# A change to a kernel

A Trainium2 kernel in raw Bass. Each change is traced through the code before it is run; then its result is given, and at the end why.

## The inputs

From the reference program:

~~~python
D_MODEL = 1024
BATCH = 1
SEQ = 2048
DEPTH = 1
CTX_LEN = 256
GRID_W = 64
D_MIX = D_MODEL
CHUNK = 128
EPS = 1e-6
RET_HEADS = 4
RET_WIDTH = D_MIX // 2
RET_DK = RET_WIDTH // RET_HEADS
RET_DV = RET_WIDTH // RET_HEADS
ROPE_BASE = 10000.0
SSD_WIDTH = D_MIX - RET_WIDTH
SSD_HEADDIM = 64
SSD_HEADS = SSD_WIDTH // SSD_HEADDIM
SSD_GROUPS = 2
SSD_HPG = SSD_HEADS // SSD_GROUPS
SSD_STATE = 128
SSD_CONV = 5
SSD_CONV_CH = SSD_WIDTH + 2 * SSD_GROUPS * SSD_STATE
D_PROJ = 4 * RET_WIDTH + SSD_WIDTH + SSD_CONV_CH + 2 * SSD_HEADS
MOE_GROUPS = 4
EXPERTS_PER_GROUP = 8
N_EXPERTS = MOE_GROUPS * EXPERTS_PER_GROUP
TOP_K = 2
D_EXPERT = D_MODEL // 2
MOE_BLOCK = 128
kernel_name = "hybrid_retention_ssd_hmoe_prefix_dit"
~~~

The reference program's inputs, by name, type and shape:

~~~text
x: float32 [1, 2048, 1024]
c: float32 [1, 1024]
ctx: float32 [1, 256, 1024]
c_ctx: float32 [1024]
w_mod: float32 [1, 1024, 6144]
b_mod: float32 [1, 6144]
norm_pre_mix: float32 [1, 1024]
norm_post_mix: float32 [1, 1024]
norm_pre_ffn: float32 [1, 1024]
norm_post_ffn: float32 [1, 1024]
w_in: float32 [1, 1024, 3600]
w_out: float32 [1, 1024, 1024]
ret_decay_f: float32 [1, 4]
ret_decay_b: float32 [1, 4]
ret_gn_w: float32 [1, 512]
ssd_conv_w: float32 [1, 5, 1024]
ssd_conv_b: float32 [1, 1024]
ssd_dt_bias_f: float32 [1, 8]
ssd_dt_bias_b: float32 [1, 8]
ssd_a_log_f: float32 [1, 8]
ssd_a_log_b: float32 [1, 8]
ssd_d: float32 [1, 8]
ssd_norm_w: float32 [1, 512]
moe_w_rg: float32 [1, 1024, 4]
moe_b_rg: float32 [1, 4]
moe_w_re: float32 [1, 4, 1024, 8]
moe_b_re: float32 [1, 4, 8]
moe_w_gate: float32 [1, 32, 1024, 512]
moe_w_up: float32 [1, 32, 1024, 512]
moe_w_down: float32 [1, 32, 512, 1024]
~~~

## The kernel

This version passes the check below. Parts that the changes do not touch are left out, as marked.

~~~python
from contextlib import ExitStack
import numpy as np
import concourse.bass as bass
from concourse import mybir
F32 = mybir.dt.float32
I32 = mybir.dt.int32
F32R = mybir.dt.float32r
U32 = mybir.dt.uint32
ALU = mybir.AluOpType
ACT = mybir.ActivationFunctionType
AX = mybir.AxisListType.X
P = 128
D = 1024
KD = D // P
SEQ = 2048
CTX = 256
NT = (SEQ + CTX) // P
NCT = CTX // P
NL = SEQ // P
RH = 4
RW = 512
SH = 8
SP_ = 64
# ... lines 24 to 37 left out
    def __init__(self, sem, per=1, credit=0):
        self.sem, self.per, self.credit = sem, per, credit
    def at(self, turn, n=None):
        return turn * self.per + (self.credit + (self.per if n is None else n))
class Landing:
    def __init__(self, sems, dmas=1, credit=0):
        self.sems, self.dmas, self.credit = sems, dmas, credit
    def sem(self, slot):
        return self.sems[slot]
    def at(self, use):
        return use * (16 * self.dmas) + (16 * self.dmas + self.credit)
class Kit:
# ... lines 50 to 56 left out
    def counter(self, name, per=1, credit=0):
        return Counter(self.semaphore(name), per, credit)
    def landing(self, name, slots=1, dmas=1, credit=0):
        return Landing([self.semaphore(f"{name}{s}") for s in range(slots)], dmas, credit)
# ... lines 61 to 64 left out
    def sb(self, name, shape, dt=F32, stack=None):
        return (stack or self.keep).enter_context(self.nc.sbuf_tensor(name, shape, dt))
# ... lines 67 to 72 left out
def globals_of(kit):
    return {
        "ident": kit.sb("ident", [P, P]),
        "csil": kit.sb("csil", [P, 2, KD]),
        "cols": kit.sb("cols", [P, 2, KD, 2]),
        "neghalf": kit.sb("neghalf", [P, 16]),
        "eps": kit.sb("eps", [P, 12]),
    }
def mixing_globals_of(kit, st):
# ... lines 82 to 88 stand in the diff
        "Dtot": kit.sb("Dtot", [P, 2, RH], stack=st),
        "sf": kit.sb("sf", [P, 2, 2, 512], stack=st),
    }
def routing_globals_of(kit):
    return {
        "tri": kit.sb("tri", [P, 5, P]),
        "mod": kit.sb("mod", [P, 4, D]),
        "wn": kit.sb("wn", [P, KD]),
        "slots": kit.sb("slots", [P, 2, NL], I32),
        "wtop": kit.sb("wtop", [P, 2, NL]),
# ... lines 99 to 101 left out
def tile_of(dram, t, lo=None, hi=None):
    v = dram[bass.ds(t, 1), :, :] if lo is None else dram[bass.ds(t, 1), :, lo:hi]
    return v.rearrange("o p f -> p (o f)")
def modulation(nc, kit, io, g, dram):
    NMOD = 4
    with ExitStack() as st:
# ... lines 108 to 115 left out
        both = kit.sb("both", [P, KD, P], stack=st)
# ... lines 117 to 132 left out
        def _(sp):
            for n, src in enumerate((io["c"].rearrange("a d -> (a d)"), io["c_ctx"])):
                sp.dma_start(ccol[:, n, :], src.rearrange("(k p) -> p k", p=P), allow_slow_non_contiguous=True).then_inc(c_in.sem(0), 16)
            sp.dma_start(ncol[:, :], io["norm_pre_mix"].rearrange("o (k p) -> p (o k)", p=P), allow_slow_non_contiguous=True).then_inc(n_in.sem(0), 16)
            sp.dma_start(g["ident"][:, :], io["ident"]).then_inc(n_in.sem(0), 16)
# ... lines 138 to 184 left out
                m = nc.tensor.transpose(colT[:, b // 4, b % 4], shift_scale[:, b * P:(b + 1) * P], g["ident"][:, :])
# ... lines 186 to 217 left out
def projection(nc, kit, io, g, dram):
    NGR = NT // 2
    HALF = KD * 512 // 2
    NB = 6
# ... lines 222 to 234 left out
    with ExitStack() as st:
# ... lines 236 to 243 left out
        tok = kit.sb("tok", [P, 2, 3 * 512], stack=st)
# ... lines 245 to 259 left out
        ssq = kit.counter("x_ssq", 2)
        rstd = kit.counter("x_rstd", 2)
# ... lines 262 to 333 left out
                        sp.dma_start(tile_of(dram["tok"], pair * 2 + j, first + lo, first + hi), tok[:, j, lo:hi]).then_inc(tok_out.sem(j), 16)
# ... lines 335 to 370 left out
        def _(act):
# ... lines 372 to 378 left out
            def modulate(t, s, j, ctx):
# ... lines 380 to 383 left out
                for k in range(KD):
                    m = nc.scalar.activation(hraw[:, k], xT[:, k], ACT.Identity,
                                             bias=g["cols"][:, 0, k, c:c + 1], scale=g["cols"][:, 1, k, c:c + 1])
# ... lines 387 to 424 left out
        def _(pe):
# ... lines 426 to 432 left out
                    m = nc.tensor.transpose(xT[:, k], xn[:, j, k * P:(k + 1) * P], g["ident"][:, :])
# ... lines 434 to 439 left out
            def products(t, p, turn, s, ctx, o):
                c, j = OUTS[p][o]
                bank = acc[:, o % NB]
# ... lines 443 to 476 left out
        def _(dve):
# ... lines 478 to 495 left out
            def turned(t, turn, j, n, o):
# ... lines 497 to 537 left out
def convolution(nc, kit, io, g, dram):
# ... lines 539 to 542 left out
    with ExitStack() as st:
# ... lines 544 to 549 left out
        bias = kit.sb("dt_bias", [P, 2, SH], stack=st)
# ... lines 551 to 558 left out
        lg = kit.sb("lg", [P, 2, RH], stack=st)
        dec = kit.sb("ret_decay", [P, 2, RH], stack=st)
# ... lines 561 to 563 left out
        nrow = kit.sb("nrow", [P, 3, D], stack=st)
        acc = kit.ps("dt_sums", [P, 2, 512], st)
        rows = kit.ps("mod_rows", [P, 2, 512], st)
        m_in = kit.landing("mod_small_in", dmas=4)
        wm_in = kit.landing("wmod_rest_in", 2)
        spread = kit.counter("c_lat_spread")
# ... lines 570 to 576 stand in the diff
        u_out = kit.landing("conv_out", 2, dmas=2, credit=32)
        padded = kit.counter("conv_padded", 6)
        tap = kit.counter("conv_tap", CONV, credit=CONV)
        silu = kit.counter("conv_silu", 1, credit=1)
        dstep = kit.counter("dt_step", 20)
# ... lines 582 to 586 left out
        def _(sp):
            for s in range(2):
                sp.sem_inc(u_out.sem(s), u_out.credit)
            one = small_in.sem(0)
            for k in range(CONV):
                sp.dma_start(cw[:, k], io["ssd_conv_w"][0, k, :].rearrange("(c p) -> p c", p=P), allow_slow_non_contiguous=True).then_inc(one, 16)
            sp.dma_start(cb[:], io["ssd_conv_b"].rearrange("o (c p) -> p (o c)", p=P), allow_slow_non_contiguous=True).then_inc(one, 16)
            for n, d in enumerate("fb"):
                sp.dma_start(bias[:, n], io[f"ssd_dt_bias_{d}"].to_broadcast([P, SH])).then_inc(one, 16)
                sp.dma_start(alog[:, n], io[f"ssd_a_log_{d}"].to_broadcast([P, SH])).then_inc(one, 16)
                sp.dma_start(dec[:, n], io[f"ret_decay_{d}"].to_broadcast([P, RH])).then_inc(one, 16)
# ... lines 598 to 604 stand in the diff
            sp.wait_ge(padded.sem, padded.at(0))
            def load(t, use, s):
                sp.wait_ge(tap.sem, tap.at(t - 2 + 1, 0))
                src = tile_of(dram["ch"], t)
                sp.dma_start(u[:, s, 2:2 + CTX], src[:, 0:CTX]).then_inc(u_in.sem(s), 16)
                sp.dma_start(u[:, s, LAT + 2:LAT + 2 + SEQ], src[:, CTX:CTX + SEQ]).then_inc(u_in.sem(s), 16)
            def store(t, use, s):
                sp.wait_ge(silu.sem, silu.at(t))
                dst = tile_of(dram["u"], t)
# ... lines 614 to 627 left out
        def _(pool):
# ... lines 629 to 631 left out
            pool.wait_ge(small_in.sem(0), small_in.at(0))
            pool.wait_ge(raw_in.sem(0), raw_in.at(0))
            for n, src in enumerate(("norm_post_mix", "norm_pre_ffn", "norm_post_ffn")):
                pool.dma_start(nrow[:, n, :], io[src].to_broadcast([P, D])).then_inc(m_in.sem(0), 16)
            pool.dma_start(bm[:], io["b_mod"][:, 4 * 512:].to_broadcast([P, NMOD * 512])).then_inc(m_in.sem(0), 16)
# ... lines 637 to 640 left out
            nc.gpsimd.tensor_scalar(nrow[:], nrow[:], float(D) ** 0.5, None, ALU.mult).then_inc(gained.sem, 1)
            pool.wait_ge(gained.sem, 1)
            done = 1
            for t in range(NMOD):
# ... lines 645 to 648 left out
                row, half = t // 2, slice(t % 2 * 512, (t % 2 + 1) * 512)
                part = g["mod"][:, row, half]
                nc.gpsimd.tensor_tensor(part, part, bm[:, t * 512:(t + 1) * 512], ALU.add).then_inc(gained.sem, 1)
# ... lines 652 to 666 left out
                    m = nc.tensor.matmul(acc[:, 0, t * 16:(t + 1) * 16], dtc[:, t * P:(t + 1) * P], g["ident"][0:32, n * 16:(n + 1) * 16], start=(n == 0), stop=(n == 1))
# ... lines 668 to 773 left out
def heads(v, n):
    return v.unsqueeze(2).to_broadcast([P, v.shape[1], n])
def tile_row(t4, t, k):
    return t4[:, bass.ds(t, 1), k, :].rearrange("p o h -> p (o h)")
def states(nc, kit, io, g, dram):
    TURNS = NT + NCT
    with ExitStack() as st:
        kv = kit.sb("s_kv", [P, 4, D], stack=st)
        uc = kit.sb("s_u", [P, 4, 6, P], stack=st)
        kd = kit.sb("s_kd", [P, 2, 512], stack=st)
        xw = kit.sb("s_xw", [P, 2, 512], stack=st)
        bt = kit.sb("s_bt", [P, 2, SG * P], stack=st)
        sb = kit.sb("s_sb", [P, 2, 2, 512], stack=st)
# ... lines 787 to 793 left out
        turned = kit.counter("s_transposed", 2, credit=8)
        bts = kit.counter("s_b_ready", 1, credit=2)
        kds = kit.counter("s_k_decayed", 1, credit=4)
        xws = kit.counter("s_x_weighted", 1, credit=2)
        dec_r = kit.counter("s_ret_decayed")
        dec = kit.counter("s_ssd_decayed")
        ups = kit.counter("s_update_ready", 1, credit=4)
        news = kit.counter("s_state_ready", 2, credit=4)
# ... lines 802 to 812 left out
        def _(sp):
            def load(t, ring, use, s, tile, back, state, stored):
                n = ring[1]
                sp.wait_ge(ups.sem, ups.at(t - 4))
                sp.wait_ge(kds.sem, kds.at(t - 4))
                sp.dma_start(kv[:, n], tile_of(dram["tok"], tile, 512, 3 * 512)).then_inc(kv_in.sem(n), 16)
                sp.wait_ge(turned.sem, turned.at(t - 4))
                sp.dma_start(uc[:, n], dram["u"][0:6, :, bass.ds(tile * P, P)].rearrange("c p t -> p c t")).then_inc(u_in.sem(n), 16)
# ... lines 821 to 831 left out
                                                heads(g["Dk"][:, int(back)], P), ALU.mult).then_inc(kds.sem, 1)
# ... lines 833 to 837 left out
        def _(pe):
            pe.sem_inc(turned.sem, turned.credit)
            pe.sem_inc(ups.sem, ups.credit)
            def body(t, ring, use, s, tile, back, state, stored):
# ... lines 842 to 844 left out
                    m = nc.tensor.transpose(xT[:, s, c * P:(c + 1) * P], uc[:, ring[1], c], g["ident"][:, :])
                m.then_inc(turned.sem, 1)
                pe.wait_ge(bts.sem, bts.at(t - 2))
                for c in range(SG):
                    m = nc.tensor.transpose(bT[:, s, c * P:(c + 1) * P], uc[:, ring[1], 4 + c], g["ident"][:, :])
                m.then_inc(turned.sem, 1)
                pe.wait_ge(kds.sem, kds.at(t))
                pe.wait_ge(news.sem, news.at(t - 2))
                for h in range(RH):
                    nc.tensor.matmul(up[:, s, 0, h * P:(h + 1) * P], kd[:, s, h * P:(h + 1) * P], kv[:, ring[1], 512 + h * P:512 + (h + 1) * P], start=True, stop=True)
                pe.wait_ge(xws.sem, xws.at(t))
# ... lines 856 to 858 left out
                m.then_inc(ups.sem, 1)
            turns(pe, body)
        @block.scalar
        def _(act):
            act.sem_inc(bts.sem, bts.credit)
            def body(t, ring, use, s, tile, back, state, stored):
                if stored:
                    act.wait_ge(news.sem, news.at(t - 1))
                    act.dma_start(tile_of(dram["sb"], tile), state[:, s].rearrange("p a b -> p (a b)")).then_inc(s_out.sem(s), 16)
                act.wait_ge(turned.sem, turned.at(t, 2))
                act.wait_ge(ups.sem, ups.at(t - 2))
                nc.scalar.activation(bt[:, s], bT[:, s, 0:SG * P], ACT.Copy).then_inc(bts.sem, 1)
            turns(act, body)
            for s in range(2):
                act.wait_ge(s_out.sem(s), 16 * NL // 2)
        @block.vector
        def _(dve):
            dve.sem_inc(xws.sem, xws.credit)
            dve.sem_inc(news.sem, news.credit)
            def body(t, ring, use, s, tile, back, state, stored):
                dve.wait_ge(turned.sem, turned.at(t, 1))
                dve.wait_ge(ups.sem, ups.at(t - 2))
                nc.vector.tensor_tensor(xw[:, s].rearrange("p (h e) -> p h e", h=SH), xT[:, s].rearrange("p (h e) -> p h e", h=SH),
                                                heads(tile_row(g["E"], tile, 4 if back else 1), SP_), ALU.mult).then_inc(xws.sem, 1)
                dve.wait_ge(zero.sem, zero.at(0))
                dve.wait_ge(news.sem, news.at(t - 1))
                nc.vector.tensor_tensor(sd[:, 0].rearrange("p (h e) -> p h e", h=RH), state[:, s, 0].rearrange("p (h e) -> p h e", h=RH),
                                                heads(g["Dtot"][:, int(back)], P), ALU.mult).then_inc(dec_r.sem, 1)
                dve.wait_ge(dec_r.sem, dec_r.at(t))
                dve.wait_ge(dec.sem, dec.at(t))
                dve.wait_ge(ups.sem, ups.at(t))
                if stored:
                    dve.wait_ge(s_out.sem(1 - s), s_out.at(use - 1 if s else use - 2))
                for n in (1, 0):
                    nc.vector.tensor_tensor(state[:, 1 - s, n], sd[:, n], up[:, s, n], ALU.add).then_inc(news.sem, 1)
# ... lines 894 to 900 stand in the diff
        qd = kit.sb("m_qd", [P, 2, 512], stack=st)
        xs = kit.sb("m_xs", [P, 512], stack=st)
        bt = kit.sb("m_bt", [P, SG * P], stack=st)
        kd = kit.sb("m_kd", [P, 512], stack=st)
        xw = kit.sb("m_xw", [P, 512], stack=st)
        dav = kit.sb("m_dav", [P, 2, SH * P], stack=st)
        sT = kit.sb("m_sT", [P, 512], stack=st)
# ... lines 908 to 914 stand in the diff
        yr = kit.sb("m_yr", [P, 512], stack=st)
# ... lines 916 to 924 stand in the diff
        y_out = kit.landing("m_y_out", 2, credit=16)
        turned = kit.counter("m_transposed", 4, credit=4)
        left = kit.counter("m_transposed_copied", 4, credit=4)
        qdec = kit.counter("m_q_decayed", 2, credit=2)
        davs = kit.counter("m_da_spread", 2, credit=2)
        kds = kit.counter("m_k_decayed", 1, credit=1)
        xws = kit.counter("m_x_weighted", 1, credit=1)
        prod = kit.counter("m_products", 3, credit=3)
        exps = kit.counter("m_decays_exp", 1, credit=1)
        sTs = kit.counter("m_scores_decayed", 1, credit=1)
        spreads = kit.counter("m_steps_spread", 1)
        gate = kit.counter("m_decays_gated", 2, credit=2)
        yret = kit.counter("m_y_ret", 1, credit=1)
        yssd = kit.counter("m_y_ssd", 2, credit=2)
        upr = kit.counter("m_ret_update_ready", 1, credit=1)
# ... lines 940 to 951 stand in the diff
        yssdn = kit.counter("m_ssd_normed", 1, credit=1)
        w_out_in = kit.landing("w_out_in", dmas=KD)
        block = st.enter_context(nc.Block())
        def turns(eng, body):
            body(-1, -1, 1)
            with eng.Fori(0, NL // 2 - 1) as i:
                for s in range(2):
                    body(i * 2 + s, i, s)
            for s in range(2):
                body(NL - 2 + s, NL // 2 - 1, s)
        def there(t):
            return not isinstance(t, int) or 0 <= t < NL
        def by(v, n):
            return v.rearrange("p (h e) -> p h e", h=n)
        @block.sync
        def _(sp):
# ... lines 968 to 994 stand in the diff
                nc.gpsimd.tensor_tensor(by(dav[:, d], SH), g["tri"][:, 2 * d].unsqueeze(1).to_broadcast([P, SH, P]),
                                        heads(tile_row(g["dd"], t + NCT, 2 + d), P), ALU.mult).then_inc(davs.sem, 1)
            def body(t, use, s):
                if there(t + 1):
                    spread(t + 1, 0)
                if there(t):
                    pool.wait_ge(stats.sem, stats.at(t))
# ... lines 1002 to 1026 stand in the diff
            for x in (turned, prod, yret, yssd, upr, ups):
                pe.sem_inc(x.sem, x.credit)
            ident = g["ident"][:, :]
            def turn(t, s, n, src, count):
# ... lines 1031 to 1036 stand in the diff
                    m = nc.tensor.transpose(bank[:, b, c * P:(c + 1) * P], src(c), ident)
                m.then_inc(turned.sem, 1)
            def body(t, use, s):
                n, nuse = 1 - s, use + s
                if there(t):
# ... lines 1042 to 1064 stand in the diff
                        for c in range(SG):
                            m = nc.tensor.matmul(bank[:, b, c * 256:(c + 1) * 256], uc[:, s, 6 + c], state[:, c * 256:(c + 1) * 256], start=True, stop=True)
                    m.then_inc(yssd.sem, 1)
                    pe.wait_ge(xws.sem, xws.at(t))
                    pe.wait_ge(left.sem, left.at(t, 4))
                    pe.wait_ge(gate.sem, gate.at(t))
                    for c in range(SG):
# ... lines 1072 to 1079 stand in the diff
                    turn(t + 1, n, 2, lambda c: uc[:, n, c], 4)
                    turn(t + 1, n, 3, lambda c: uc[:, n, 4 + c], SG)
                    pe.wait_ge(news.sem, news.at(t, 1))
                    for h in range(RH):
                        m = nc.tensor.matmul(bank[:, 4, h * P:(h + 1) * P], qk[:, 1, h * P:(h + 1) * P], qk[:, 0, h * P:(h + 1) * P], start=True, stop=True)
                    m.then_inc(prod.sem, 1)
                    pe.wait_ge(news.sem, news.at(t))
                    for c in range(SG):
                        m = nc.tensor.matmul(bank[:, 7, c * P:(c + 1) * P], uc[:, n, 4 + c], uc[:, n, 6 + c], start=True, stop=True)
                    m.then_inc(prod.sem, 1)
                    pe.wait_ge(davs.sem, davs.at(t + 1))
                    pe.wait_ge(ysum.sem, ysum.at(t, 2))
                    for half in range(2):
                        for d in range(2):
                            m = nc.tensor.matmul(bank[:, 5 + half], g["tri"][:, 1 + 2 * d], dav[:, d, half * 512:(half + 1) * 512], start=(d == 0), stop=(d == 1))
                    m.then_inc(prod.sem, 1)
# ... lines 1096 to 1102 stand in the diff
                for h in range(SH):
                    m = nc.scalar.activation(G[:, h], g["tri"][:, 0], ACT.Identity,
                                             scale=g["dd"][:, bass.ds(t + NCT, 1), 0, h:h + 1].rearrange("p a b -> p (a b)"),
                                             bias=g["dd"][:, bass.ds(t + NCT, 1), 1, h:h + 1].rearrange("p a b -> p (a b)"))
                m.then_inc(spreads.sem, 1)
            def body(t, use, s):
                if there(t + 1):
                    steps(t + 1)
# ... lines 1111 to 1121 stand in the diff
                    nc.scalar.activation(bt[:], bank[:, 3, 0:SG * P], ACT.Copy).then_inc(left.sem, 1)
                if there(t):
                    act.wait_ge(ssd_gated.sem, ssd_gated.at(t))
                    nc.scalar.activation(sq[:], t1[:], ACT.Square, accum_out=rs[:, 4:5]).then_inc(ssq.sem, 1)
                if there(t + 1):
# ... lines 1127 to 1132 stand in the diff
            turns(act, body)
            for s in range(2):
# ... lines 1135 to 1142 stand in the diff
                    dve.wait_ge(spreads.sem, spreads.at(t))
                    dve.wait_ge(exps.sem, exps.at(t))
                    nc.vector.tensor_tensor(L[:], L[:], G[:], ALU.mult).then_inc(gate.sem, 1)
                    dve.wait_ge(gate.sem, gate.at(t, 1))
                    dve.wait_ge(prod.sem, prod.at(t, 2))
                    nc.vector.tensor_tensor(L[:].rearrange("p (c r) n -> p c r n", c=SG), L[:].rearrange("p (c r) n -> p c r n", c=SG),
                                            bank[:, 7, 0:SG * P].rearrange("p (c n) -> p c n", c=SG).unsqueeze(2).to_broadcast([P, SG, SH // SG, P]), ALU.mult).then_inc(gate.sem, 1)
                    dve.wait_ge(yret.sem, yret.at(t))
                    for h in range(RH):
                        m = nc.vector.bn_stats(bn[:, h], bank[:, 0, h * P:(h + 1) * P])
                    m.then_inc(stats.sem, 1)
                    dve.wait_ge(stats.sem, stats.at(t, 1))
                    dve.wait_ge(upr.sem, upr.at(t))
                    dve.wait_ge(dec.sem, dec.at(t))
                    nc.vector.tensor_tensor(g["sf"][:, 1 - s, 0], sd[:, 0], bank[:, 4], ALU.add).then_inc(news.sem, 1)
# ... lines 1158 to 1198 stand in the diff
        w = g["w_out"]
        wh = kit.sb("r_w_high", [P, KD, D], F32R, stack=st)
        wl = kit.sb("r_w_low", [P, KD, D], F32R, stack=st)
        wr = kit.sb("r_wr", [P, KD, NG + NE], stack=st)
        br = kit.sb("r_br", [P, NG + NE], stack=st)
        y = kit.sb("r_y", [P, 2, D], stack=st)
        x = kit.sb("r_x", [P, 2, D], stack=st)
        yT = kit.sb("r_yT", [P, 2, 2, KD, P], F32R, stack=st)
        hT = kit.sb("r_hT", [P, 2, KD, P], stack=st)
        sq = kit.sb("r_sq", [P, D], stack=st)
# ... lines 1209 to 1213 left out
        py = kit.ps("r_py", [P, 2, 2, 512], st)
# ... lines 1215 to 1234 left out
        both = kit.sb("o_both", [P, 2, NE], stack=st)
# ... lines 1236 to 1254 left out
        NA, NB = 15, 8
# ... lines 1256 to 1264 left out
        wsc = kit.counter("r_w_scaled")
# ... lines 1266 to 1270 left out
        prod = kit.counter("r_product")
# ... lines 1272 to 1289 left out
        def there(t):
            return 0 <= t < NL
        @block.sync
        def _(sp):
# ... lines 1294 to 1305 left out
            one = w_l.sem(0)
# ... lines 1307 to 1353 left out
        def _(pe):
            for x_ in (hTt, lgp):
                pe.sem_inc(x_.sem, x_.credit)
            ident = g["ident"][:, :]
# ... lines 1358 to 1447 left out
        def _(dve):
# ... lines 1449 to 1455 left out
            def choose(r):
# ... lines 1457 to 1464 left out
                V.tensor_tensor(l8[:, s, 0:NG], pl[:, 0:NG], br[:, 0:NG], ALU.add).then_inc(lgs.sem, 1)
                V.tensor_tensor(le[:].rearrange("p a b -> p (a b)"), pl[:, NG:NG + NE], br[:, NG:NG + NE], ALU.add).then_inc(lgs.sem, 1)
# ... lines 1467 to 1483 left out
            def place(r):
# ... lines 1485 to 1495 left out
                link(V.tensor_tensor(rank[:], pr[:, 0:NE], first[:], ALU.add))
                link(V.tensor_tensor(wr2[:], oh[:, s], rank[:].unsqueeze(1).to_broadcast([P, 2, NE]), ALU.mult))
                link(V.tensor_reduce(sl[:], wr2[:], AX, ALU.add))
                link(V.tensor_copy(g["slots"][:, :, r], sl[:]))
                if r == NL - 1:
                    link(V.tensor_scalar(nb[:], pr[0:1, NE:2 * NE], 1.0, float(P - 1), ALU.max, ALU.add))
                    link(V.tensor_single_scalar(g["blocks"][:], nb[:], 7, ALU.arith_shift_right))
            def body(t, use, s):
                if there(t + 1):
                    dve.wait_ge(yTh.sem, yTh.at(t + 1))
                    nc.vector.tensor_tensor(yT[:, 1 - s, 1], pT[:], yT[:, 1 - s, 0].bitcast(F32), ALU.subtract).then_inc(yTl.sem, 1)
# ... lines 1507 to 1513 stand in the diff
                if there(t - 1):
                    dve.wait_ge(rstd_x.sem, rstd_x.at(t - 1))
                    dve.wait_ge(h2_out.sem(1 - s), h2_out.at(use + (s - 2)))
                    dve.wait_ge(hTt.sem, hTt.at(t - 3)) if there(t - 3) else None
                    nc.vector.scalar_tensor_tensor(out=h2[:, 1 - s], in0=x1[:, 1 - s], scalar=ss[:, 3:4], in1=g["mod"][:, 2], op0=ALU.mult, op1=ALU.mult).then_inc(h2m.sem, 1)
                    dve.wait_ge(h2m.sem, h2m.at(t - 1))
                    nc.vector.tensor_tensor(h2[:, 1 - s], h2[:, 1 - s], g["mod"][:, 1], ALU.add).then_inc(h2s.sem, 1)
                if there(t):
# ... lines 1522 to 1526 left out
                    dve.wait_ge(x_in.sem(s), x_in.at(use))
                    dve.wait_ge(x1_out.sem(s), x1_out.at(use - 1))
                    if there(t - 2):
                        dve.wait_ge(h2m.sem, h2m.at(t - 2))
                    nc.vector.tensor_tensor(x1[:, s], yn[:], x[:, s], ALU.add).then_inc(x1s.sem, 1)
# ... lines 1532 to 1545 left out
def experts(nc, kit, io, g, dram):
    MAXB = NL
    HALF = THIRD // 2
    with ExitStack() as st:
# ... lines 1550 to 1567 left out
        y_out = kit.landing("e_y_out")
# ... lines 1569 to 1587 left out
        def over_blocks(eng, body, enter=None):
# ... lines 1589 to 1591 left out
            left = eng.alloc_register("e_blocks_left")
            def one(following):
# ... lines 1594 to 1621 left out
        def _(pool):
# ... lines 1623 to 1643 left out
            def load(b, row, following):
                advance(b)
                pool.wait_ge(xTt.sem, xTt.at(b - 1))
                pool.sem_inc(junk.sem, 1)
                pool.dma_start(ids[:], dram["ids"][bass.ds(row, P), :]).then_inc(ids_in.sem(0), 16)
                pool.wait_ge(ids_in.sem(0), ids_in.at(b))
                pool.sem_inc(junk.sem, 1)
                gather()
                scatter(b)
# ... lines 1653 to 1664 left out
        def _(pe):
            for x_ in (xTt, prodG, hTt, prodY):
                pe.sem_inc(x_.sem, x_.credit)
            ident = g["ident"][:, :]
# ... lines 1669 to 1787 left out
def combine(nc, kit, io, g, dram):
    B = 3
    with ExitStack() as st:
# ... lines 1791 to 1799 left out
        ssq = kit.counter("c_ssq")
        eps_added = kit.counter("c_eps_added")
        rstd = kit.counter("c_rstd")
# ... lines 1803 to 1810 left out
        def _(sp):
            def load(t):
                if t >= B:
                    sp.wait_ge(summed.sem, summed.at(t - B))
                for k in range(2):
                    sp.dma_start(yy[:, t % B, k], dram["ys"][k * SEQ + t * P:k * SEQ + (t + 1) * P, :]).then_inc(y_in.sem(t % B), 16)
                if t >= B:
                    sp.wait_ge(outs.sem, outs.at(t - B))
                sp.dma_start(x1[:, t % B], dram["x1"][t]).then_inc(x_in.sem(t % B), 16)
# ... lines 1820 to 1837 left out
        def _(dve):
            def add(t):
# ... lines 1840 to 1858 left out
def program(nc, io):
    kit = Kit(nc)
# ... lines 1861 to 1863 left out
    dram = {
# ... lines 1865 to 1926 left out
    arrays, io = {}, {}
# ... lines 1928 to 1930 left out
        io[name] = nc.dram_tensor(f"in_{name}_dram", a.shape, _mybir.dt.from_np(a.dtype), kind="ExternalInput").ap()
# ... lines 1932 to 1938 left out
~~~

## The check

Each version is built for the chip and then run in the instruction-level simulator with its race detector on. The run must end, and the outputs must be finite and agree with the reference within bounds. A version can fail by a data race, a semaphore race, a deadlock, NaN or inf, wrong values, a read of memory that it has not written, or a refusal by the build. The simulator fills memory that was never written with NaN and refuses most reads of bytes that still belong to an earlier tile.

## Change 1, to the kernel above

~~~diff
--- before.py
+++ after.py
@@ -82,7 +82,6 @@
     return {
         "E": kit.sb("E", [P, NT, 6, SH], stack=st),
         "dd": kit.sb("dd", [P, NT, 4, SH], stack=st),
-        "dskip": kit.sb("dskip", [P, SH], stack=st),
         "DT": kit.sb("DT", [P, RH, P], stack=st),
         "Dq": kit.sb("Dq", [P, 2, RH, P], stack=st),
         "Dk": kit.sb("Dk", [P, 2, RH], stack=st),
@@ -570,7 +569,7 @@
         mrow = kit.counter("mod_rest_acc", 1, credit=2)
         mcopy = kit.counter("mod_rest_left", 1, credit=2)
         gained = kit.counter("mod_rest_gained", 8)
-        small_in = kit.landing("conv_small_in", dmas=18)
+        small_in = kit.landing("conv_small_in", dmas=17)
         raw_in = kit.landing("dt_raw_in")
         dtt = kit.counter("dt_turned")
         u_in = kit.landing("conv_in", 2, dmas=2)
@@ -598,7 +597,6 @@
             sp.dma_start(g["tri"][:], io["tri"]).then_inc(one, 16)
             sp.dma_start(rel[:], io["rel"]).then_inc(one, 16)
             sp.dma_start(relk[:], io["relk"]).then_inc(one, 16)
-            sp.dma_start(g["dskip"][:], io["ssd_d"].to_broadcast([P, SH])).then_inc(one, 16)
             sp.dma_start(g["wn"][:, 0:4], io["ret_gn_w"].rearrange("o (k p) -> p (o k)", p=P), allow_slow_non_contiguous=True).then_inc(one, 16)
             sp.dma_start(g["wn"][:, 4:8], io["ssd_norm_w"].rearrange("o (k p) -> p (o k)", p=P), allow_slow_non_contiguous=True).then_inc(one, 16)
             sp.dma_start(dtc[:], dram["dt"]).then_inc(raw_in.sem(0), 16)
@@ -894,7 +892,10 @@
             turns(dve, body)
 def mixing(nc, kit, io, g, dram):
     with ExitStack() as st:
-        tok = kit.sb("m_tok", [P, 2, 5 * 512], stack=st)
+        qkt = kit.sb("m_qk_tokens", [P, 2, 2 * 512], stack=st)
+        tok = kit.sb("m_tok", [P, 2, 3 * 512], stack=st)
+        skip = kit.sb("m_skip", [P, 4, P], stack=st)
+        dcol = kit.sb("m_skip_by_channel", [P, 4], stack=st)
         uc = kit.sb("m_u", [P, 2, NCH, P], stack=st)
         sb = kit.sb("m_sb", [P, 2, 2, 512], stack=st)
         qk = kit.sb("m_qk", [P, 2, 512], stack=st)
@@ -908,7 +909,6 @@
         L = kit.sb("m_L", [P, SH, P], stack=st)
         G = kit.sb("m_G", [P, SH, P], stack=st)
         sd = kit.sb("m_sd", [P, 2, 512], stack=st)
-        xd = kit.sb("m_xd", [P, 512], stack=st)
         t1 = kit.sb("m_t1", [P, 512], stack=st)
         t2 = kit.sb("m_t2", [P, 512], stack=st)
         t3 = kit.sb("m_t3", [P, 512], stack=st)
@@ -916,9 +916,13 @@
         bn = kit.sb("m_bn", [P, RH, 6], stack=st)
         mv = kit.sb("m_mv", [P, RH, 2], stack=st)
         rs = kit.sb("m_rs", [P, 8], stack=st)
+        nm = kit.sb("m_minus_mean", [P, RH], stack=st)
         sq = kit.sb("m_sq", [P, 512], stack=st)
         yc = kit.sb("m_y", [P, 2, D], stack=st)
         bank = kit.ps("m_bank", [P, 8, 512], st)
+        qk_in = kit.landing("m_qk_in", 2)
+        d_in = kit.landing("m_skip_in", dmas=2)
+        skips = kit.counter("m_skip_spread", 4)
         tok_in = kit.landing("m_tok_in", 2)
         u_in = kit.landing("m_u_in", 2)
         sb_in = kit.landing("m_sb_in", 2)
@@ -940,12 +944,12 @@
         ups = kit.counter("m_ssd_update_ready", 1, credit=1)
         dec = kit.counter("m_state_decayed", 2, credit=2)
         news = kit.counter("m_state_ready", 2, credit=2)
-        skip = kit.counter("m_skip_ready", 1, credit=1)
+        nms = kit.counter("m_minus_mean_ready")
         stats = kit.counter("m_head_stats", 2)
         rstd = kit.counter("m_rstd", 2)
         eps_added = kit.counter("m_eps_added", 2)
         yrs = kit.counter("m_ret_normed", 2, credit=2)
-        ysum = kit.counter("m_ssd_summed", 5, credit=5)
+        ysum = kit.counter("m_ssd_summed", 4, credit=4)
         ssq = kit.counter("m_ssd_ssq", 1, credit=1)
         ssd_gated = kit.counter("m_ssd_gated", 1, credit=1)
         ret_gated = kit.counter("m_ret_gated", 1, credit=1)
@@ -968,27 +972,36 @@
             for s in range(2):
                 sp.sem_inc(y_out.sem(s), y_out.credit)
             def load(t, use, s, tile):
-                sp.wait_ge(ups.sem, ups.at(t - 2))
+                sp.wait_ge(turned.sem, turned.at(t - 2, 2))
+                sp.wait_ge(kds.sem, kds.at(t - 2))
+                issue_qk(s, tile)
                 sp.wait_ge(yssd.sem, yssd.at(t - 2))
+                issue_u(s, tile)
+                sp.wait_ge(upr.sem, upr.at(t - 2))
                 sp.wait_ge(ssd_gated.sem, ssd_gated.at(t - 2))
                 sp.wait_ge(ret_gated.sem, ret_gated.at(t - 2))
-                issue(t, use, s, tile)
-            def issue(t, use, s, tile):
+                issue_tok(s, tile)
+            def issue_qk(s, tile):
+                sp.dma_start(qkt[:, s], tile_of(dram["tok"], tile, 0, 2 * 512)).then_inc(qk_in.sem(s), 16)
+            def issue_u(s, tile):
                 sp.dma_start(uc[:, s], dram["u"][:, :, bass.ds(tile * P, P)].rearrange("c p t -> p c t")).then_inc(u_in.sem(s), 16)
-                sp.dma_start(tok[:, s], tile_of(dram["tok"], tile, 0, 5 * 512)).then_inc(tok_in.sem(s), 16)
                 sp.dma_start(sb[:, s].rearrange("p a b -> p (a b)"), tile_of(dram["sb"], tile)).then_inc(sb_in.sem(s), 16)
+            def issue_tok(s, tile):
+                sp.dma_start(tok[:, s], tile_of(dram["tok"], tile, 2 * 512, 5 * 512)).then_inc(tok_in.sem(s), 16)
+            for half in range(2):
+                sp.dma_start(dcol[half * 64:half * 64 + 64, :], io["ssd_d"].rearrange("o (c h) -> o h c", h=2)[:, half].to_broadcast([64, 4]), allow_slow_non_contiguous=True).then_inc(d_in.sem(0), 16)
             for s in range(2):
-                issue(s, 0, s, NCT + s)
+                issue_qk(s, NCT + s)
+                issue_u(s, NCT + s)
+                issue_tok(s, NCT + s)
             for k in range(KD):
                 sp.dma_start(g["w_out"][:, k], io["w_out"][0, k * P:(k + 1) * P, :]).then_inc(w_out_in.sem(0), 16)
-            with sp.Fori(0, NL // 2 - 1) as i:
-                for s in range(2):
-                    t = i * 2 + (2 + s)
-                    load(t, i + 1, s, t + NCT)
+            for t in range(2, NL):
+                load(t, t // 2, t % 2, t + NCT)
             sp.wait_ge(w_out_in.sem(0), w_out_in.at(0))
         @block.gpsimd
         def _(pool):
-            for x in (davs, kds, dec, skip, ssd_gated, ret_gated):
+            for x in (davs, kds, dec, ssd_gated, ret_gated):
                 pool.sem_inc(x.sem, x.credit)
             def spread(t, d):
                 pool.wait_ge(prod.sem, prod.at(t - 1))
@@ -1002,25 +1015,23 @@
                     rstd_root(nc, g, pool, eps_added, t, 1, rs[:, 0:4], mv[:, :, 1], 1).then_inc(rstd.sem, 1)
                 if there(t + 1):
                     spread(t + 1, 1)
-                    pool.wait_ge(tok_in.sem(1 - s), tok_in.at(use + s))
+                    pool.wait_ge(qk_in.sem(1 - s), qk_in.at(use + s))
                     pool.wait_ge(upr.sem, upr.at(t))
-                    nc.gpsimd.tensor_tensor(by(kd[:], RH), by(tok[:, 1 - s, 512:1024], RH), heads(g["Dk"][:, 0], P), ALU.mult).then_inc(kds.sem, 1)
+                    nc.gpsimd.tensor_tensor(by(kd[:], RH), by(qkt[:, 1 - s, 512:1024], RH), heads(g["Dk"][:, 0], P), ALU.mult).then_inc(kds.sem, 1)
                 if there(t):
                     pool.wait_ge(yrs.sem, yrs.at(t, 2))
                     pool.wait_ge(y_out.sem(s), y_out.at(use - 1))
-                    nc.gpsimd.tensor_tensor(yc[:, s, 0:512], yr[:], tok[:, s, 3 * 512:4 * 512], ALU.mult).then_inc(ret_gated.sem, 1)
-                    pool.wait_ge(ysum.sem, ysum.at(t, 5))
+                    pool.wait_ge(tok_in.sem(s), tok_in.at(use))
+                    nc.gpsimd.tensor_tensor(yc[:, s, 0:512], yr[:], tok[:, s, 512:1024], ALU.mult).then_inc(ret_gated.sem, 1)
+                    pool.wait_ge(ysum.sem, ysum.at(t, 4))
                     pool.wait_ge(yssdn.sem, yssdn.at(t - 1))
-                    nc.gpsimd.tensor_tensor(t1[:], t3[:], tok[:, s, 4 * 512:5 * 512], ALU.mult).then_inc(ssd_gated.sem, 1)
+                    nc.gpsimd.tensor_tensor(t1[:], t3[:], tok[:, s, 1024:1536], ALU.mult).then_inc(ssd_gated.sem, 1)
                     pool.wait_ge(ssq.sem, ssq.at(t))
                     rstd_root(nc, g, pool, eps_added, t, 2, rs[:, 5:6], rs[:, 4:5], 512).then_inc(rstd.sem, 1)
                 if there(t + 1):
                     pool.wait_ge(news.sem, news.at(t))
                     nc.gpsimd.tensor_tensor(by(sd[:, 0], RH), by(g["sf"][:, 1 - s, 0], RH), heads(g["Dtot"][:, 0], P), ALU.mult).then_inc(dec.sem, 1)
                     nc.gpsimd.tensor_tensor(by(sd[:, 1], SH), by(g["sf"][:, 1 - s, 1], SH), heads(tile_row(g["E"], t + (1 + NCT), 2), SP_), ALU.mult).then_inc(dec.sem, 1)
-                    pool.wait_ge(left.sem, left.at(t + 1, 3))
-                    pool.wait_ge(ysum.sem, ysum.at(t))
-                    nc.gpsimd.tensor_tensor(by(xd[:], SH), by(xs[:], SH), heads(g["dskip"][:], SP_), ALU.mult).then_inc(skip.sem, 1)
             turns(pool, body)
         @block.tensor
         def _(pe):
@@ -1031,6 +1042,8 @@
                 b, which = 2 + n % 2, n + 1
                 if n >= 2:
                     pe.wait_ge(left.sem, left.at(t, which - 2))
+                    if n == 2:
+                        pe.wait_ge(qdec.sem, qdec.at(t))
                 else:
                     pe.wait_ge(left.sem, left.at(t - 1, which + 2))
                 for c in range(count):
@@ -1042,23 +1055,24 @@
                     pe.wait_ge(sTs.sem, sTs.at(t))
                     pe.wait_ge(qdec.sem, qdec.at(t))
                     pe.wait_ge(sb_in.sem(s), sb_in.at(use))
+                    pe.wait_ge(tok_in.sem(s), tok_in.at(use))
                     pe.wait_ge(news.sem, news.at(t - 1))
                     pe.wait_ge(yrs.sem, yrs.at(t - 1))
                     for h in range(RH):
                         e = slice(h * P, (h + 1) * P)
-                        nc.tensor.matmul(bank[:, 0, e], sT[:, e], tok[:, s, 1024 + h * P:1024 + (h + 1) * P], start=True, stop=False)
+                        nc.tensor.matmul(bank[:, 0, e], sT[:, e], tok[:, s, e], start=True, stop=False)
                         nc.tensor.matmul(bank[:, 0, e], qd[:, 0, e], g["sf"][:, s, 0, e], start=False, stop=False)
                         m = nc.tensor.matmul(bank[:, 0, e], qd[:, 1, e], sb[:, s, 0, e], start=False, stop=True)
                     m.then_inc(yret.sem, 1)
                     pe.wait_ge(kds.sem, kds.at(t))
                     for h in range(RH):
                         e = slice(h * P, (h + 1) * P)
-                        m = nc.tensor.matmul(bank[:, 4, e], kd[:, e], tok[:, s, 1024 + h * P:1024 + (h + 1) * P], start=True, stop=True)
+                        m = nc.tensor.matmul(bank[:, 4, e], kd[:, e], tok[:, s, e], start=True, stop=True)
                     m.then_inc(upr.sem, 1)
                 if there(t + 1):
-                    pe.wait_ge(tok_in.sem(n), tok_in.at(nuse))
+                    pe.wait_ge(qk_in.sem(n), qk_in.at(nuse))
                     for which in range(2):
-                        turn(t + 1, n, which, lambda h: tok[:, n, which * 512 + h * P:which * 512 + (h + 1) * P], RH)
+                        turn(t + 1, n, which, lambda h: qkt[:, n, which * 512 + h * P:which * 512 + (h + 1) * P], RH)
                 if there(t):
                     pe.wait_ge(exps.sem, exps.at(t))
                     for b, state in ((5, g["sf"][:, s, 1]), (6, sb[:, s, 1])):
@@ -1072,8 +1086,11 @@
                         m = nc.tensor.matmul(bank[:, 7, c * 256:(c + 1) * 256], bt[:, c * P:(c + 1) * P], xw[:, c * 256:(c + 1) * 256], start=True, stop=True)
                     m.then_inc(ups.sem, 1)
                     pe.wait_ge(ysum.sem, ysum.at(t - 1))
-                    for h in range(SH):
-                        m = nc.tensor.matmul(bank[:, 1, h * SP_:(h + 1) * SP_], L[:, h], xs[:, h * SP_:(h + 1) * SP_], start=True, stop=True)
+                    pe.wait_ge(skips.sem, skips.at(0))
+                    for c in range(4):
+                        nc.tensor.matmul(bank[:, 1, c * P:(c + 1) * P], uc[:, s, c], skip[:, c], start=True, stop=False)
+                        for h in (2 * c, 2 * c + 1):
+                            m = nc.tensor.matmul(bank[:, 1, h * SP_:(h + 1) * SP_], L[:, h], xs[:, h * SP_:(h + 1) * SP_], start=False, stop=(h % 2 == 1))
                     m.then_inc(yssd.sem, 1)
                 if there(t + 1):
                     pe.wait_ge(u_in.sem(n), u_in.at(nuse))
@@ -1096,7 +1113,7 @@
             turns(pe, body)
         @block.scalar
         def _(act):
-            for x in (left, exps, ssq):
+            for x in (left, exps, ssq, yrs, yssdn):
                 act.sem_inc(x.sem, x.credit)
             def steps(t):
                 act.wait_ge(gate.sem, gate.at(t - 1, 1))
@@ -1111,11 +1128,17 @@
                     for n in range(2):
                         act.wait_ge(turned.sem, turned.at(t + 1, n + 1))
                         act.wait_ge(prod.sem, prod.at(t, 1))
-                        act.wait_ge(qdec.sem, qdec.at(t))
                         nc.scalar.activation(qk[:, n], bank[:, 2 + n], ACT.Copy).then_inc(left.sem, 1)
+                if there(t):
+                    act.wait_ge(nms.sem, nms.at(t))
+                    act.wait_ge(ret_gated.sem, ret_gated.at(t - 1))
+                    for h in range(RH):
+                        m = nc.scalar.activation(yr[:, h * P:(h + 1) * P], bank[:, 0, h * P:(h + 1) * P], ACT.Identity, bias=nm[:, h:h + 1], scale=rs[:, h:h + 1])
+                        if h % 2:
+                            m.then_inc(yrs.sem, 1)
+                if there(t + 1):
                     act.wait_ge(turned.sem, turned.at(t + 1, 3))
                     act.wait_ge(yssd.sem, yssd.at(t))
-                    act.wait_ge(skip.sem, skip.at(t))
                     nc.scalar.activation(xs[:], bank[:, 2], ACT.Copy).then_inc(left.sem, 1)
                     act.wait_ge(turned.sem, turned.at(t + 1, 4))
                     act.wait_ge(ups.sem, ups.at(t))
@@ -1127,6 +1150,9 @@
                     act.wait_ge(prod.sem, prod.at(t + 1))
                     nc.scalar.activation(L[:].rearrange("p h n -> p (h n)"), bank[:, 5:7].rearrange("p a b -> p (a b)"), ACT.Exp).then_inc(exps.sem, 1)
                 if there(t):
+                    act.wait_ge(rstd.sem, rstd.at(t, 2))
+                    act.wait_ge(y_out.sem(s), y_out.at(use - 1))
+                    nc.scalar.activation(yc[:, s, 512:D], t1[:], ACT.Copy, scale=rs[:, 5:6]).then_inc(yssdn.sem, 1)
                     act.wait_ge(ret_gated.sem, ret_gated.at(t))
                     act.wait_ge(yssdn.sem, yssdn.at(t))
                     act.dma_start(tile_of(dram["y"], t + NCT), yc[:, s]).then_inc(y_out.sem(s), 16)
@@ -1135,8 +1161,11 @@
                 act.wait_ge(y_out.sem(s), y_out.at(NL // 2 - 1))
         @block.vector
         def _(dve):
-            for x in (qdec, xws, sTs, gate, news, yrs, ysum, yssdn):
+            for x in (qdec, xws, sTs, gate, news, ysum):
                 dve.sem_inc(x.sem, x.credit)
+            dve.wait_ge(d_in.sem(0), d_in.at(0))
+            for c in range(4):
+                nc.vector.tensor_scalar(skip[:, c], g["ident"][:, :], dcol[:, c:c + 1], None, ALU.mult).then_inc(skips.sem, 1)
             def body(t, use, s):
                 if there(t):
                     tile = t + NCT
@@ -1158,41 +1187,33 @@
                     for h in range(RH):
                         m = nc.vector.bn_aggr(mv[:, h], bn[:, h])
                     m.then_inc(stats.sem, 1)
+                if there(t + 1):
+                    dve.wait_ge(turned.sem, turned.at(t + 1, 1))
+                    dve.wait_ge(yret.sem, yret.at(t))
+                    for d in range(2):
+                        nc.vector.tensor_tensor(qd[:, d], bank[:, 2], g["Dq"][:, d].rearrange("p h n -> p (h n)"), ALU.mult).then_inc(qdec.sem, 1)
+                if there(t):
+                    dve.wait_ge(rstd.sem, rstd.at(t, 1))
+                    dve.wait_ge(yrs.sem, yrs.at(t - 1))
+                    nc.vector.scalar_tensor_tensor(out=nm[:], in0=mv[:, :, 0], scalar=-1.0, in1=rs[:, 0:4], op0=ALU.mult, op1=ALU.mult).then_inc(nms.sem, 1)
                     dve.wait_ge(yssd.sem, yssd.at(t, 1))
                     dve.wait_ge(ssd_gated.sem, ssd_gated.at(t - 1))
                     nc.vector.tensor_tensor(by(t3[:], SH), by(bank[:, 5], SH), heads(tile_row(g["E"], tile, 0), SP_), ALU.mult).then_inc(ysum.sem, 1)
                     nc.vector.tensor_tensor(by(t2[:], SH), by(bank[:, 6], SH), heads(tile_row(g["E"], tile, 3), SP_), ALU.mult).then_inc(ysum.sem, 1)
                     dve.wait_ge(ups.sem, ups.at(t))
                     nc.vector.tensor_tensor(g["sf"][:, 1 - s, 1], sd[:, 1], bank[:, 7], ALU.add).then_inc(news.sem, 1)
-                    dve.wait_ge(rstd.sem, rstd.at(t, 1))
-                    dve.wait_ge(ret_gated.sem, ret_gated.at(t - 1))
-                    for h in range(RH):
-                        m = nc.vector.tensor_scalar(yr[:, h * P:(h + 1) * P], bank[:, 0, h * P:(h + 1) * P], mv[:, h, 0:1], rs[:, h:h + 1], ALU.subtract, ALU.mult)
-                        if h % 2:
-                            m.then_inc(yrs.sem, 1)
+                    dve.wait_ge(ysum.sem, ysum.at(t, 2))
+                    nc.vector.tensor_tensor(t3[:], t3[:], t2[:], ALU.add).then_inc(ysum.sem, 1)
                     dve.wait_ge(yssd.sem, yssd.at(t, 2))
-                    dve.wait_ge(ysum.sem, ysum.at(t, 1))
+                    dve.wait_ge(ysum.sem, ysum.at(t, 3))
                     nc.vector.tensor_tensor(t3[:], t3[:], bank[:, 1], ALU.add).then_inc(ysum.sem, 1)
-                    dve.wait_ge(ysum.sem, ysum.at(t, 3))
-                    dve.wait_ge(skip.sem, skip.at(t))
-                    nc.vector.tensor_tensor(t2[:], t2[:], xd[:], ALU.add).then_inc(ysum.sem, 1)
-                    dve.wait_ge(ysum.sem, ysum.at(t, 4))
-                    nc.vector.tensor_tensor(t3[:], t3[:], t2[:], ALU.add).then_inc(ysum.sem, 1)
                 if there(t + 1):
                     tile = t + (1 + NCT)
-                    dve.wait_ge(left.sem, left.at(t + 1, 1))
-                    dve.wait_ge(yret.sem, yret.at(t))
-                    for d in range(2):
-                        nc.vector.tensor_tensor(qd[:, d], qk[:, 0], g["Dq"][:, d].rearrange("p h n -> p (h n)"), ALU.mult).then_inc(qdec.sem, 1)
                     dve.wait_ge(left.sem, left.at(t + 1, 3))
                     dve.wait_ge(ups.sem, ups.at(t))
                     nc.vector.tensor_tensor(by(xw[:], SH), by(xs[:], SH), heads(tile_row(g["E"], tile, 1), SP_), ALU.mult).then_inc(xws.sem, 1)
                     dve.wait_ge(prod.sem, prod.at(t + 1, 1))
                     nc.vector.tensor_tensor(sT[:], bank[:, 4], g["DT"][:].rearrange("p h n -> p (h n)"), ALU.mult).then_inc(sTs.sem, 1)
-                if there(t):
-                    dve.wait_ge(rstd.sem, rstd.at(t, 2))
-                    dve.wait_ge(y_out.sem(s), y_out.at(use - 1))
-                    nc.vector.tensor_scalar(yc[:, s, 512:D], t1[:], rs[:, 5:6], 512.0 ** 0.5, ALU.mult, ALU.mult).then_inc(yssdn.sem, 1)
             turns(dve, body)
 def residual(nc, kit, io, g, dram):
     with ExitStack() as st:
@@ -1507,7 +1528,7 @@
                 if isinstance(t, int) and t == -1:
                     for k in range(KD + 1):
                         if k < KD:
-                            nc.vector.tensor_scalar(w[:, k], w[:, k], g["wn"][:, k:k + 1], None, ALU.mult).then_inc(wsc.sem, 1)
+                            nc.vector.tensor_scalar(w[:, k], w[:, k], g["wn"][:, k:k + 1], 1.0 if k < 4 else 512.0 ** 0.5, ALU.mult, ALU.mult).then_inc(wsc.sem, 1)
                         if k:
                             dve.wait_ge(whs.sem, whs.at(k - 1))
                             nc.vector.tensor_tensor(wl[:, k - 1], w[:, k - 1], wh[:, k - 1].bitcast(F32), ALU.subtract).then_inc(wls.sem, 1)
~~~

### Trace

1. The diff in order.
- `dskip` and its DMA go; `small_in` has dmas 18→17.
- `m_tok` splits into `qkt` (2×512) and `tok` (3×512). `skip` [P,4,P], `dcol` and `nm` are new; `xd` goes.
- New semaphores are `qk_in`, `d_in`, `skips` (4) and `nms`; the counter `skip` goes; `ysum` 5→4.
- Sync: loads split in three, unrolled for t=2..15.
- Pool: `kd` reads `qkt`, the gates read the new `tok` offsets, and the `xd` product goes.
- Tensor: `qdec` wait before the third transpose; the D skip becomes a matmul in bank 1.
- Scalar: writes `yr` from bank 0 and `yc[:, s, 512:D]`; drops its `qdec` and `skip` waits.
- Vector: builds `skip`, computes `qd` from bank 2, writes `nm`, reorders the sums.
- Residual: `w` rows k≥4 gain 512**0.5.

2. Small loads. The printed DMAs on `one` are 5 taps, 1 `cb`, 6 for two directions, 3 (`tri`, `rel`, `relk`) and 2 `wn`. That is 17, as declared.

3. SBUF. `qkt` 8192 + `tok` 12288 equals the old 20480 bytes. `skip` adds 2048 and `xd` frees 2048; the rest is tens of bytes. Space does not decide anything.

4. Does `dcol` hold the right heads? For block c and partition p the channel is 128c+p, hence head 2c+p//64. The view `"o (c h) -> o h c"` at `half` gives heads 2c+half on 64 partitions. `d_in.at(0)` is 32, two DMAs of 16, and Vector waits for it before `skip[:, c] = ident * dcol`. `skips.at(0)` is 4, met by four products before Tensor reads `skip`.

5. Bank 1 accumulation. For c=0, `start=True` clears the bank's bits and sets columns 0–127; heads 0 and 1 add at 0–63 and 64–127. For c=1 the start clears all bits again, but columns 0–127 are complete and keep their data, as the Trainium skill's PSUM page states that only bits are cleared. The groups follow one another, so no open sum is lost. `uc[:, s, c]` transposed times the diagonal is D·x in token order.

6. Can a reload overtake a reader? `load(2)` waits `turned.at(0, 2)` = 0+4+2 = 6 and `kds.at(0)` = 2: both transposes and the `kd` product, all readers of `qkt`. `issue_u` waits `yssd.at(0)`, whose last increment follows the skip matmuls, the last readers of `uc`; `sb` is read earlier on Tensor. `issue_tok` waits `upr` and both gates. For t=15 the same waits use turn 13. Every reader is covered.

7. Are the landings counted correctly? At t=-1, use=-1, s=1, so `qk_in.sem(0)` is awaited at use 0 = 16. At t=0 slot 1 is awaited at use 0; at t=1 slot 0 at use 1 = 32. At t=14 slot 1 is awaited at use 7. `tok_in` is now awaited by Tensor before `yret` and by Pool before `ret_gated`. The new offsets 0, 512 and 1024 match a load from column 1024.

8. `yr` on Scalar. `nms.at(t)` = t+1 follows `rstd.at(t, 1)`, so `nm` and `rs[:, 0:4]` are complete; -mean·rs as bias and rs as scale give (x-mean)·rs. `ret_gated.at(t - 1)` protects `yr`. Tensor's next bank 0 write waits `yrs.at(t - 1)`, now incremented by Scalar after heads 1 and 3. The Vector read of bank 0 by `bn_stats` precedes `nms`. `nm` reuse waits `yrs.at(t - 1)`. Scalar now posts the `yrs` and `yssdn` credits, and Vector's list drops them.

9. Sums. `ysum` increments are t3 (1), t2 (2), t3+t2 (3), t3+bank 1 (4). Tensor's `ysum.at(t, 2)` still frees banks 5 and 6, and `ysum.at(t - 1)` frees bank 1. Pool waits for 4. The count is consistent.

10. `yssdn` on Scalar: `rstd.at(t, 2)` orders `rs[:, 5:6]`, `y_out` orders `yc`, and Pool's next `t1` write waits `yssdn.at(t - 1)`. The dropped 512**0.5 moves to `w` rows 4–7, exactly the SSD half, so the product is unchanged.

11. Could the new order lock? In body(t), Vector's `qd` needs `turned.at(t + 1, 1)`, which Tensor issues after `upr`, needing `left.at(t, 3)` from the previous body. `nms` then needs Pool's `rstd`, whose printed predecessors are met by `prod.at(t)` of the previous body. Tensor's third transpose needs `qdec.at(t + 1)`, which Vector issues before any `yssd` wait. No cycle closes in printed lines; the lines omitted around `turns` and `rstd_root` are not assumed.

12. Bank 2 has two readers now. Scalar runs `qk[:, n], bank[:, 2 + n]` with n=0 after `turned.at(t + 1, 1)` and `prod.at(t, 1)`. Vector runs `qd[:, d], bank[:, 2]` after `turned.at(t + 1, 1)` and `yret.at(t)`. At t=-1, `prod.at(-1, 1)` is 1 and `yret.at(-1)` is 1, both met by credits, so after the `skip` setup `turned` = 5 releases both. Does any line order them? Scalar's removed `qdec.at(t)` named the old turn and would not. Vector's removed `left.at(t + 1, 1)` did order Vector after the Scalar copy of bank 2. Tensor's new `qdec.at(t)` only keeps the next write away. In a middle trip, t=4, Vector reaches `qd` after `bn_aggr`, again with no wait on `left` for turn 5. The pair is unordered on every turn.

13. Are two reads harmless? No value is overwritten, so a byte-level hazard is absent. The Trainium skill's PSUM page, however, states that ScalarE and VectorE on one bank and quadrant collide, read with read included, with wrong data for the readers. Both operands cover all 512 columns and 128 partitions of bank 2, so all four quadrants are shared.

14. Weighing. Loads, counts, values and waits elsewhere close. The one unclosed place is the Scalar and Vector read pair on bank 2, first met at t=-1. The forecast is a PSUM bank conflict; the uncertainty is whether the detector counts two reads, since a purely byte-level one would let this version pass.

Verdict before the run: it fails with a data race (chance of passing: 46 in 100).

### Result

The version failed with a data race.

~~~text
PsumBankConflict: PSUM bank conflict (core 0): DVE READ(m_bank) and the earlier Activation READ(m_bank) both use PSUM bank 2, partitions 0-31, and nothing orders them: the earlier instruction is Activation instruction #542 and engine DVE is only synchronized with Activation instructions through #533.
Prior Instruction I-5770 : ACT Activation wait:S[m_products]>=1 out=[dt.float32@m_qk_set:[[1024, 128], [1, 512]]] in=[dt.float32@m_bank_set+1024:[[4096, 128], [1, 512]], 0, 1, 0] func=ActivationFunctionType.Copy  update:S[m_transposed_copied]++1
Current Instruction I-6197 : DVE TensorTensor wait:S[m_y_ret]>=1 out=[dt.float32@m_qd_set:[[1024, 128], [1, 512]]] in=[dt.float32@m_bank_set+1024:[[4096, 128], [1, 512]], dt.float32@Dq_set:[[1024, 128], [1, 512]]] op=AluOpType.mult  update:S[m_q_decayed]++1
~~~

## Trying a fix

Step 12 found this fault. Activation #542 is the `qk` copy, I-5770, and the Vector multiply into `qd`, I-6197, reads the same bank 2; Vector is synchronized only through #533. The repair restores the order on `left` that Vector lost.

~~~diff
--- before.py
+++ after.py
@@ -1190,4 +1190,5 @@
                 if there(t + 1):
                     dve.wait_ge(turned.sem, turned.at(t + 1, 1))
+                    dve.wait_ge(left.sem, left.at(t + 1, 1))
                     dve.wait_ge(yret.sem, yret.at(t))
                     for d in range(2):
~~~

At t=-1 the wait is for 5: four credits and the first `qk` copy. That copy needs nothing from the `qd` products it now precedes, so no cycle opens, and the third transposes still wait for `qdec`. No count or space changes. The remaining risk is a later fault hidden by this early stop, such as in the bank 1 groups or the moved Scalar writes; the trace favors a pass. Chance of passing: 83 in 100.

The patched version passed the check.

The patched version passed, so its added order introduces no deadlock in the simulator and no later fault appeared; it was not run on a chip. The patch cures the fault: the `qd` products follow the Scalar copy of bank 2. It gives up the freedom of those products to run before or alongside that copy. Vector's `turned` wait beside it is now implied by `left`. Vector still reads bank 2 directly.

## Why change 1 failed

The deciding rule comes from the message and the Trainium skill's PSUM page alike: two engines on one bank and quadrant collide, reads included. Before the change Vector read `qk[:, 0]` after `left.at(t + 1, 1)`, so bank 2 had one reader. On trn2 that page reports `PSUM_COLLISION` and mostly wrong data for overlapping readers, so a chip run could be harmed; this kernel was not run on a chip.

The trace in hindsight. Step 12 decided it, and step 13 supplied the read-with-read rule; both hold.

The first result settles step 14's doubt "whether the detector counts two reads": it does. That run stopped at the conflict and could not confirm step 11's finding of no cycle. The patched version ran to its end with one more wait in place, which agrees with that finding. Step 11 is wrong in two details that leave its finding standing. It counts `turns` among the omitted lines, though the `turns` of `mixing` is printed. It also lets `prod.at(t)` meet all the printed predecessors of Pool's `rstd`, but Pool waits for `stats.at(t)` too, which Vector's `bn_aggr` meets before the `qd` products.

To carry over. When a change lets a second engine read a PSUM bank directly instead of the copied SBUF tile, look for a wait, or a chain of waits, that orders the two readers, because reads by different engines on the same bank and quadrant also conflict.
